# A change to a kernel

A Trainium2 kernel in Tile. Each change is traced through the code before it is run; then its result is given, and at the end why.

## The inputs

From the reference program:

~~~python
D_MODEL = 1024
BATCH = 1
SEQ = 1024
DEPTH = 1
N_MIXERS = 2
N_META = 16
FOX_HEADS = 16
FOX_HEAD_DIM = D_MODEL // FOX_HEADS
FOX_Q_BLOCK = 128
HGRN_EXPAND = 128
HGRN_HEADS = D_MODEL // HGRN_EXPAND
HGRN_DK = HGRN_EXPAND
HGRN_DV = D_MODEL // HGRN_HEADS
HGRN_CHUNK = 64
FFN_HIDDEN = -(-8 * D_MODEL // (3 * 256)) * 256
N_FOX = (DEPTH + N_MIXERS - 1) // N_MIXERS
N_HGRN = DEPTH // N_MIXERS
EPS = 1e-6
kernel_name = "fox_hgrn2_interleaved_meta_trunk"
_drawn_inputs = setup_inputs
def setup_inputs(seed: int = 0) -> dict:
    key = jax.random.key(seed)
    ks = jax.random.split(key, 18)
    D = D_MODEL
    nrm = lambda k, shape, fan: jax.random.normal(k, shape, jnp.float32) * fan ** -0.5
    gain = lambda k, shape: 1.0 + 0.02 * jax.random.normal(k, shape, jnp.float32)
    return {
        "x": jax.random.normal(ks[0], (BATCH, SEQ, D), jnp.float32),
        "meta_tokens": jax.random.normal(ks[1], (N_META, D), jnp.float32),
        "attn_norm": gain(ks[2], (DEPTH, D)),
        "ffn_norm": gain(ks[3], (DEPTH, D)),
        "final_norm": gain(ks[4], (D,)),
        "fox_w_in": nrm(ks[5], (N_FOX, D, 4 * D + FOX_HEADS), D),
        "fox_b_f": jax.random.uniform(ks[6], (N_FOX, FOX_HEADS), jnp.float32, 1.0, 4.0),
        "fox_q_norm": gain(ks[7], (N_FOX, FOX_HEAD_DIM)),
        "fox_k_norm": gain(ks[8], (N_FOX, FOX_HEAD_DIM)),
        "fox_w_out": nrm(ks[9], (N_FOX, D, D), D),
        "hgrn_w_in": nrm(ks[10], (N_HGRN, D, 4 * D), D),
        "hgrn_lower_bounds": 0.1 * jax.random.normal(ks[11], (DEPTH, D), jnp.float32),
        "hgrn_g_norm": gain(ks[12], (N_HGRN, HGRN_DV)),
        "hgrn_w_out": nrm(ks[13], (N_HGRN, D, D), D),
        "ffn_w_in": nrm(ks[14], (DEPTH, D, 2 * FFN_HIDDEN), D),
        "ffn_w_out": nrm(ks[15], (DEPTH, FFN_HIDDEN, D), FFN_HIDDEN),
    }
def setup_inputs(seed=0):
    import zlib
    import numpy as np
    out = dict(_drawn_inputs(seed))
    spreads = {}
    factors = {'meta_tokens': 3.561,
     'attn_norm': 8.0,
     'ffn_norm': 4.117,
     'final_norm': 2.873,
     'fox_q_norm': 8.0,
     'fox_k_norm': 8.0}
    for name, (base, spread) in spreads.items():
        noise = np.random.default_rng([zlib.crc32(name.encode()), seed]).standard_normal(out[name].shape)
        drawn = base * np.exp(spread * noise) if base else spread * noise
        out[name] = __import__('jax').numpy.asarray(drawn.astype(out[name].dtype))
    for name, factor in factors.items():
        out[name] = (out[name] * factor).astype(out[name].dtype)
    return out
~~~

## The kernel

This version passes the check below. Parts that the changes do not touch are left out, as marked.

~~~python
from contextlib import ExitStack
import concourse.bass as bass
import concourse.tile as tile
from concourse import bass_isa, mybir
from concourse._compat import with_exitstack
from concourse.masks import make_identity
F32 = mybir.dt.float32
F32R = mybir.dt.float32r
AF = mybir.ActivationFunctionType
ALU = mybir.AluOpType
AX = mybir.AxisListType
RED_MAX = bass_isa.ReduceOp.max
P = 128
D = 1024
L = 1040
META = 16
NK = 8
NT = 9
HID = 2816
NHT = HID // P
NHP = NHT // 2
EPS = 1e-6
NEG = -1.0e30
FILL = (0, 3, 6, 9)
ACT_SET = "natural_log_exp_and_others"
SILU_SET = "silu_and_others"
def f32v(ap):
    return ap.bitcast(F32)
@with_exitstack
def fox_block(ctx, tc, hT, hN, wqkvg, w0f, w0g, wo, w1, w2, g_attn, g_ffn, g_fin, g_q, g_k, b_f, out):
    nc = tc.nc
    PS = bass.MemoryType.PSUM
    cpool = ctx.enter_context(tc.tile_pool(name="cpool", bufs=1))
    dpool = ctx.enter_context(tc.tile_pool(name="dpool", bufs=1, space=bass.MemoryType.DRAM))
    nc.scalar.preload_act_table_set(ACT_SET)
    ident = cpool.tile([P, P], F32, tag="ident", name="ident")
    make_identity(nc, ident)
    epsb = cpool.tile([P, 1], F32, tag="epsb", name="epsb")
    nc.gpsimd.memset(epsb, EPS)
    gd = dpool.tile([NK, P, D], F32, tag="gd", name="gd")
    ogd = dpool.tile([NK - 1, P, D], F32, tag="ogd", name="ogd")
    rxd = dpool.tile([NT, P], F32, tag="rxd", name="rxd")
    hd = dpool.tile([NK, P, D], F32, tag="hd", name="hd")
    hnd = dpool.tile([4, P, D], F32, tag="hnd", name="hnd")
    gq_d = {
        n: dpool.tile([NHP, P, 512], F32, tag=f"q{n}", name=f"q{n}")
        for n in ("a11", "a12", "a22", "s1", "s2", "s3", "s4")
    }
    def rsqrt_newton(pool, y, v, shape, tag, tmp=None):
        y0, a = tmp or [pool.tile(shape, F32, tag=tag + u, name=tag + u) for u in ("y0", "a")]
        nc.scalar.activation(y0, v, AF.Ln, bias=epsb[: shape[0]], scale=1.0)
        nc.scalar.activation(y0, y0, AF.Exp, bias=0.0, scale=-0.5)
        nc.vector.tensor_tensor(a, y0, y0, ALU.mult)
        nc.vector.scalar_tensor_tensor(a, v, EPS, a, ALU.add, ALU.mult)
        nc.vector.tensor_scalar(a, a, -0.5, 1.5, ALU.mult, ALU.add)
        nc.vector.tensor_tensor(y, a, y0, ALU.mult)
    big = ctx.enter_context(tc.tile_pool(name="big", bufs=1))
    wp = ctx.enter_context(tc.tile_pool(name="wp", bufs=2))
    ap_ = ctx.enter_context(tc.tile_pool(name="ap", bufs=2))
    sm = ctx.enter_context(tc.tile_pool(name="sm", bufs=1))
    ps = ctx.enter_context(tc.tile_pool(name="ps", bufs=2, space=PS))
    BANKS = {'m': 4, 'S': 3, 'O': 1}
    def bank(tag, name):
        return ps.tile([P, 512], F32, tag=tag, name=name, bufs=BANKS[tag])
    gA = big.tile([P, NK], F32, tag="gA", name="gA")
    nc.sync.dma_start(gA, g_attn)
    def stage_w_k(p, k, w):
        n = 400 if p == 0 else 512
        raw = wp.tile([P, 512], F32, tag="wraw", name=f"wraw{p}_{k}", bufs=3)
        if p == 0:
            nc.sync.dma_start(raw[:, :n], w0f[k])
        else:
            nc.sync.dma_start(raw[:, :512], wqkvg[p - 1, k])
        wh = wp.tile([P, 512], F32R, tag="wh", name=f"wh{p}_{k}", bufs=8)
        wl = wp.tile([P, 512], F32R, tag="wl", name=f"wl{p}_{k}", bufs=8)
        nc.scalar.copy(wh[:, :n], raw[:, :n])
        eng = nc.gpsimd if p == 0 else nc.vector
        eng.tensor_tensor(wl[:, :n], raw[:, :n], f32v(wh[:, :n]), ALU.subtract)
        w[0].append(wh)
        w[1].append(wl)
    def stage_w(p):
        w = ([], [])
        for k in range(NK):
            stage_w_k(p, k, w)
        return w
    BUFS = {"sb": 10, "rm": 4, "raw": 4, "tmp": 4, "cmb": 6}
    NARROW = 3
    def t512(tag, name, dt=F32):
        return ap_.tile([P, 512], dt, tag=tag, name=name, bufs=BUFS[tag])
    xhb = big.tile([P, NK, D], F32R, tag="xh", name="xhb")
    xlb = big.tile([P, NK, D], F32R, tag="xl", name="xlb")
    xh = [xhb[:, k] for k in range(NK)]
    xl = [xlb[:, k] for k in range(NK)]
    xtail = big.tile([P, 48 * NK + 80], F32R, tag="xtail", name="xtail")
    nc.gpsimd.memset(f32v(xtail), 0.0)
    xlast = [xtail[:, 48 * k : 48 * k + P] for k in range(NK)]
    one = big.tile([P, 1], F32, tag="one", name="one")
    nc.gpsimd.memset(one, 1.0)
    pss = bank("O", "pss")
    xsum = ap_.tile([P, L], F32, tag="K", name="xsum", bufs=2)
    w0 = ([], [])
    for k in range(NK):
        if k == 0:
            stage_w_k(0, k, w0)
        xr = ap_.tile([P, L], F32, tag="VKV"[k % 3], name=f"xr{k}", bufs=2)
# ... lines 106 to 111 left out
        for cs in (slice(0, 512), slice(512, D)) if k == 0 else (slice(0, D),):
            nc.scalar.mul(xh[k][:, cs], xr[:, cs], g)
            nc.vector.scalar_tensor_tensor(xl[k][:, cs], xr[:, cs], g, f32v(xh[k][:, cs]), ALU.mult, ALU.subtract)
        th, tl = xlast[k][:, 0:16], xlast[k][:, 32:48]
        nc.vector.tensor_scalar(th, xr[:, D:L], g, None, ALU.mult)
        nc.vector.scalar_tensor_tensor(tl, xr[:, D:L], g, f32v(th), ALU.mult, ALU.subtract)
        if k == 0:
            nc.scalar.activation(xsum, xr, AF.Square, bias=0.0, scale=1.0)
        else:
            nc.scalar.activation(xr, xr, AF.Square, bias=0.0, scale=1.0)
            nc.vector.tensor_tensor(xsum, xsum, xr, ALU.add)
    gq = big.tile([P, 1], F32, tag="gq", name="gq")
    gk = big.tile([P, 1], F32, tag="gk", name="gk")
    nc.sync.dma_start(gq, g_q)
    nc.sync.dma_start(gk, g_k)
    gqk = big.tile([P, 1], F32, tag="gqk", name="gqk")
    nc.vector.tensor_scalar(gqk, gq, gk, 0.125, ALU.mult, ALU.mult)
    bfb = big.tile([P, 16], F32, tag="bfb", name="bfb")
    nc.sync.dma_start(bfb, b_f.partition_broadcast(P))
    for j in range(NT):
        cs = slice(D, L) if j == 0 else slice((j - 1) * P, j * P)
        nc.tensor.matmul(pss[: cs.stop - cs.start, j : j + 1], lhsT=xsum[:, cs], rhs=one, start=True, stop=True)
    vx = big.tile([P, NT], F32, tag="vx", name="vx")
    nc.gpsimd.memset(vx, 1.0)
    nc.vector.tensor_scalar(vx[:, 1:], pss[:, 1:NT], 1.0 / D, None, ALU.mult)
    nc.vector.tensor_scalar(vx[:META, 0:1], pss[:META, 0:1], 1.0 / D, None, ALU.mult)
    rx = big.tile([P, NT], F32, tag="rx", name="rx")
    rsqrt_newton(sm, rx, vx, [P, NT], "rx")
    rx2 = big.tile([P, NT], F32, tag="rx2", name="rx2")
    nc.vector.tensor_tensor(rx2, rx, rx, ALU.mult)
    nc.vector.tensor_scalar(rx2, rx2, 1.0 / 64.0, None, ALU.mult)
    fraw = t512("tmp", "fraw")[:, :144].rearrange("p (a b) -> p a b", a=NT)
    nbias = [big.tile([P, NT, 16], F32, tag=f"nb{c}", name=f"nb{c}") for c in range(2)]
    state = {}
    def proj_begin(p):
        st = state[p] = {}
        st["raw"] = [t512("raw", f"raw{p}_{t}").rearrange("p (j c) -> p j c", j=2) for t in range(4)]
        st["raw0"] = ap_.tile([P, P], F32, tag="raw0", name=f"raw0_{p}", bufs=1)
        st["V"] = ap_.tile([P, NT, P], F32, tag="V", name=f"V{p}", bufs=2)
        st["ssq"] = sm.tile([P, NT, 4], F32, tag="ssq", name=f"ssq{p}", bufs=2)
        nc.gpsimd.memset(st["ssq"], 1.0)
    def proj_mm(p, j, k, pj):
        cols = slice(P if j == 0 else 0, 400 if p == 0 else 384)
        wh, wl = (w[k][:, cols] for w in st_w[p])
        o = pj[:, cols]
        if j == 0:
            nc.tensor.matmul(o, lhsT=xlast[k], rhs=wh, start=(k == 0), stop=False)
            nc.tensor.matmul(o, lhsT=xlast[k], rhs=wl, start=False, stop=(k == NK - 1))
        else:
            sl = slice((j - 1) * P, j * P)
            nc.tensor.matmul(o, lhsT=xh[k][:, sl], rhs=wh, start=(k == 0), stop=False)
            nc.tensor.matmul(o, lhsT=xh[k][:, sl], rhs=wl, start=False, stop=False)
            nc.tensor.matmul(o, lhsT=xl[k][:, sl], rhs=wh, start=False, stop=(k == NK - 1))
    def proj_evac(p, j, pj):
        st = state[p]
        q0, heads, m = (P, slice(2, 4), META) if j == 0 else (0, slice(0, 4), P)
        src = pj
        if j == 0:
            n = 400 if p == 0 else 384
            src = t512("tmp", f"last{p}")[:META]
            nc.scalar.copy(src[:, P:n], pj[32:48, P:n])
            nc.vector.tensor_tensor(src[:, P:n], pj[:META, P:n], src[:, P:n], ALU.add)
        if p == 0:
            nc.vector.tensor_copy(fraw[:m, j, :], src[:m, 384:400])
        sq = t512("tmp", f"sq{p}_{j}")
        nc.scalar.activation(sq[:m, q0:256], src[:m, q0:256], AF.Square, bias=0.0, scale=1.0)
        raw = st["raw0"][:m] if j == 0 else st["raw"][(j - 1) // 2][:, (j - 1) % 2]
        nc.scalar.copy(raw, src[:m, q0:256])
        nc.vector.tensor_reduce(
            st["ssq"][:m, j, heads], sq[:m, q0:256].rearrange("p (h d) -> p h d", d=64), AX.X, ALU.add
        )
        if j == 0:
            nc.vector.tensor_scalar(st["V"][:m, 0], src[:m, 256:384], rx[:m, j : j + 1], None, ALU.mult)
        else:
            v = ap_.tile([P, P], F32, tag="vr", name=f"vr{p}_{j}", bufs=3)
            nc.vector.tensor_scalar(v, src[:, 256:384], rx[:, j : j + 1], None, ALU.mult)
            nc.sync.dma_start(st["V"][META:, j - 1], v[: P - META])
            nc.sync.dma_start(st["V"][:META, j], v[P - META :])
    def proj_unit(p, j):
        if j == 0:
            proj_begin(p)
        pj = bank("m", f"pj{p}_{j}")
        for k in range(NK):
            proj_mm(p, j, k, pj)
        proj_evac(p, j, pj)
    def forget_unit():
        z = t512("sb", "fz")[:, :144].rearrange("p (a b) -> p a b", a=NT)
        zm = t512("sb", "fzm")[:META, :16]
        nc.gpsimd.memset(z[:, 0], 30000.0)
        for o, j, n, k in ((zm.unsqueeze(1), slice(0, 1), META, 1), (z[:, 1:], slice(1, NT), P, 8)):
            nc.vector.tensor_tensor(o, fraw[:n, j], rx[:n, j].unsqueeze(2).broadcast_to([n, k, 16]), ALU.mult)
            nc.vector.tensor_tensor(o, o, bfb[:n].unsqueeze(1).broadcast_to([n, k, 16]), ALU.add)
        nc.sync.dma_start(z[P - META :, 0], zm)
        a = t512("sb", "fa")[:, :144].rearrange("p (a b) -> p a b", a=NT)
        nc.scalar.activation(a, z, AF.Abs, bias=0.0, scale=1.0)
        nc.scalar.activation(a, a, AF.Exp, bias=0.0, scale=-1.0)
        nc.scalar.activation(a, a, AF.Ln, bias=1.0, scale=1.0)
        lf = t512("sb", "flf")[:, :160].rearrange("p (a b) -> p a b", b=16)
        nc.gpsimd.memset(lf[:, NT], 0.0)
        nc.vector.scalar_tensor_tensor(lf[:, :NT], z, 0.0, a, ALU.min, ALU.subtract)
        pre = t512("sb", "fpre")[:, :144].rearrange("p (a b) -> p a b", a=NT)
        nc.vector.memset(pre[:, 0], 0.0)
        for j in range(1, NT):
            nc.vector.tensor_tensor(pre[:, j], pre[:, j - 1], lf[:, j - 1], ALU.add)
        ones = t512("sb", "ones")[:, :P]
# ... lines 217 to 233 left out
    def norm_unit(p, b):
        st = state[p]
        js = slice(5 * b, 5 + 4 * b)
        w = 5 - b
        tn = t512("tmp", f"nt{p}_{b}")
        v, r, *tn = (tn[:, 4 * w * q : 4 * w * q + 4 * w].rearrange("p (a b) -> p a b", b=4) for q in range(4))
        nc.vector.tensor_tensor(v, st["ssq"][:, js], rx2[:, js].unsqueeze(2).broadcast_to([P, w, 4]), ALU.mult)
        rsqrt_newton(None, r, v, [P, w, 4], "n", tn)
        nc.vector.tensor_tensor(r, r, rx[:, js].unsqueeze(2).broadcast_to([P, w, 4]), ALU.mult)
        for t in (2 * b, 2 * b + 1):
            o = st["raw"][t].rearrange("p j (h d) -> p (j h) d", h=4)
            rs = slice(1 - b + 2 * (t - 2 * b), 3 - b + 2 * (t - 2 * b))
            rr = r[:, rs].rearrange("p j h -> p (j h)").unsqueeze(2).broadcast_to([P, 8, 64])
            nc.vector.tensor_tensor(o, o, rr, ALU.mult)
        if b == 0:
            o = st["raw0"][:META].rearrange("p (h d) -> p h d", h=2)
            nc.vector.tensor_tensor(o, o, r[:META, 0, 2:4].unsqueeze(2).broadcast_to([META, 2, 64]), ALU.mult)
    def stack_unit(p, b):
        st = state[p]
        if b == 0:
            st["Q"] = [[None, None], [None, None]]
            st["K"] = [ap_.tile([P, L], F32R, tag="K", name=f"K{p}_{e}", bufs=2) for e in range(2)]
        def split(src, w, hi, lo, gain):
            if gain is not None:
                nc.scalar.mul(hi, src[:, :w], gain)
                nc.vector.scalar_tensor_tensor(lo, src[:, :w], gain, f32v(hi), ALU.mult, ALU.subtract)
            else:
                nc.scalar.copy(hi, src[:, :w])
                nc.vector.tensor_tensor(lo, src[:, :w], f32v(hi), ALU.subtract)
        def put_k(parts, pos):
            for e in range(2):
                for u in range(2):
                    nc.sync.dma_start(
                        f32v(st["K"][e][64 * u : 64 * u + 64, pos]), f32v(parts[u][64 * e : 64 * e + 64])
                    )
        def window(which):
            pt = bank("m", f"pt{'qk'[which]}{p}_{b}")
            for i in range(4):
                t = st["raw"][2 * b + i // 2][:, i % 2, which * P : (which + 1) * P]
                nc.tensor.transpose(pt[:, i * P : (i + 1) * P], t, ident)
            return pt
        pt = window(1)
        t = [t512("tmp", f"tk{p}_{b}_{u}", F32R) for u in range(2)]
        split(pt, 512, t[0], t[1], None)
        put_k(t, slice(META + 512 * b, META + 512 * b + 512))
        pt = window(0)
        t = [t512("tmp", f"tq{p}_{b}_{u}", F32R) for u in range(2)]
        split(pt, 512, t[0], t[1], gqk)
        for e in range(2):
            q = st["Q"][e][b] = ap_.tile(
                [P, D], F32R, tag="Q", name=f"Q{p}_{e}_{b}", bufs=4
            ).rearrange("p (u t) -> p u t", u=2)
            for v in range(2):
                for u in range(2):
                    nc.sync.dma_start(f32v(q[64 * v : 64 * v + 64, u]), f32v(t[u][64 * e : 64 * e + 64]))
        if b == 0:
            pt = bank("m", f"ptl{p}")
            nc.tensor.transpose(pt[:, :META], st["raw0"][:META], ident[:META, :META])
            t = [ap_.tile([P, META], F32R, tag=f"tl{u}", name=f"tl{p}_{u}") for u in range(2)]
            split(pt, META, t[0], t[1], None)
            put_k(t, slice(0, META))
    ones = cpool.tile([P, 64], F32, tag="ones", name="ones")
    nc.gpsimd.memset(ones, 1.0)
    def attn_scores(p, e, c):
        st = state[p]
        b = META + 512 * c
        js = [j for j in range(NT) if j * P < b + 512]
        head = 2 * p + e
        q, kk = st["Q"][e][c], st["K"][e]
        sts = []
        rm = t512("rm", f"rm{head}_{c}")
        for j in js:
            s = max(0, j * P - b)
            w = 512 - s
            n = P if w > META else META
            s0 = min(s, 256) if w > META else s
            psx = bank("S", f"S{head}_{c}_{j}")
            nc.tensor.matmul(psx[:n, s0:], lhsT=kk[:, j * P : j * P + n], rhs=q[:, 0, s0:], start=True, stop=False)
            nc.tensor.matmul(psx[:n, s0:], lhsT=kk[:, j * P : j * P + n], rhs=q[:, 1, s0:], start=False, stop=True)
            if w == 512:
                sj = t512("sb", f"sb{head}_{c}_{j}")
            else:
                sj = ap_.tile([P, w], F32, tag=f"S{w}", name=f"sb{head}_{c}_{j}", bufs=NARROW)
            sj = sj[:n]
            nc.scalar.activation(
                sj, psx[:n, s:], AF.Identity, bias=nbias[c][:n, j, head : head + 1], scale=1.0
            )
            t_end = min(512, j * P + P - b)
            if t_end > s:
                nc.gpsimd.affine_select(
                    out=sj[:, : t_end - s], in_=sj[:, : t_end - s], compare_op=ALU.is_ge, fill=NEG,
                    base=b + s - j * P, pattern=[[1, t_end - s]], channel_multiplier=-1,
                )
            sts.append((j, s, n, sj))
        s1, sj1 = sts[1][1], sts[1][3]
        nc.vector.tensor_tensor(rm[:, s1:], sts[0][3][:, s1:], sj1, ALU.max)
        if s1 > 0:
            nc.vector.tensor_copy(rm[:, :s1], sts[0][3][:, :s1])
        for j, s, n, sj in sts[2:]:
            nc.vector.tensor_tensor(rm[:n, s:], rm[:n, s:], sj, ALU.max)
        nc.gpsimd.partition_all_reduce(rm, rm, P, RED_MAX)
        st[e, c] = sts, rm
    def attn_exp(p, e, c):
        sts, mx = state[p][e, c]
        for j, s, n, sj in sts:
            nc.vector.tensor_tensor(sj, sj, mx[:n, s:], ALU.subtract)
            nc.scalar.activation(sj, sj, AF.Exp, bias=0.0, scale=1.0)
    def attn_out(p, c):
        st = state[p]
        po = bank("O", f"O{p}_{c}")
        nt = len(st[0, c][0])
        for i in range(nt):
            for e in range(2):
                j, s, n, sj = st[e, c][0][i]
                r = slice(64 * e, 64 * e + 64)
                nc.tensor.matmul(po[r, s:], lhsT=st["V"][:n, j, r], rhs=sj, start=(i == 0), stop=(i == nt - 1))
        o_t = t512("cmb", f"o{p}_{c}")
        nc.scalar.copy(o_t, po)
        for i in range(1, nt):
            for e in range(2):
                total = st[e, c][0][0][3]
                j, s, n, sj = st[e, c][0][i]
                nc.gpsimd.tensor_tensor(total[:n, s:], total[:n, s:], sj, ALU.add)
        pz = bank("O", f"Z{p}_{c}")
        for e in range(2):
            nc.tensor.matmul(
                pz[64 * e : 64 * e + 64], lhsT=ones, rhs=st[e, c][0][0][3], start=True, stop=True
            )
        s_t = t512("cmb", f"s{p}_{c}")
        nc.scalar.activation(s_t, pz, AF.Ln, bias=0.0, scale=1.0)
        st["o", c] = o_t, s_t
    def gate_unit(p):
        whs, wls = gate0 if p == 0 else st_w[p]
        gs = slice(0, P) if p == 0 else slice(384, 512)
        pgs = [bank("m", f"pg{p}_{hf}") for hf in range(2)]
        for k in range(NK):
            for hf in range(2):
                sl = slice(512 * hf, 512 * hf + 512)
                pg = pgs[hf]
                nc.tensor.matmul(pg, lhsT=whs[k][:, gs], rhs=xh[k][:, sl], start=(k == 0), stop=False)
                nc.tensor.matmul(pg, lhsT=whs[k][:, gs], rhs=xl[k][:, sl], start=False, stop=False)
                nc.tensor.matmul(pg, lhsT=wls[k][:, gs], rhs=xh[k][:, sl], start=False, stop=(k == NK - 1))
        for hf in range(2):
            cs = slice(512 * hf, 512 * hf + 512)
            g = t512("tmp", f"G{p}_{hf}")
            nc.sync.dma_start(g, rxd.rearrange("(o a) b -> o (a b)", o=1)[:, P : P + D][:, cs].partition_broadcast(P))
            nc.vector.tensor_tensor(g, pgs[hf], g, ALU.mult)
            nc.sync.dma_start(gd[p, :, cs], g)
    def combine_load(p, c):
        g = state[p]["g", c] = t512("cmb", f"cg{p}_{c}")
        nc.sync.dma_start(g, gd[p, :, 512 * c : 512 * c + 512])
        a = t512("tmp", f"Ga{p}_{c}")
        nc.scalar.activation(a, g, AF.Abs, bias=0.0, scale=1.0)
        nc.scalar.activation(a, a, AF.Exp, bias=0.0, scale=-1.0)
        nc.scalar.activation(a, a, AF.Ln, bias=1.0, scale=1.0)
        nc.vector.scalar_tensor_tensor(g, g, 0.0, a, ALU.min, ALU.subtract)
    def combine_unit(p, c):
        o_t, s_t = state[p]["o", c]
        g = state[p]["g", c]
        nc.vector.tensor_tensor(g, g, s_t, ALU.subtract)
        nc.scalar.activation(g, g, AF.Exp, bias=0.0, scale=1.0)
        nc.vector.tensor_tensor(o_t, o_t, g, ALU.mult)
        if p + 1 < NK:
            nc.sync.dma_start(ogd[p, :, 512 * c : 512 * c + 512], o_t)
    h1 = []
    def oproj(hf):
        cs = slice(512 * hf, 512 * hf + 512)
        ob = big.tile([P, NK, D], F32R, tag=("xh", "xl")[hf], name=f"ob{hf}")
        def raw_tile(name, src):
            raw = wp.tile([P, 512], F32, tag="wraw", name=name, bufs=3)
            nc.sync.dma_start(raw, src)
            return raw
        def stage_o(k):
            raw = state[k]["o", hf][0] if k == NK - 1 else raw_tile(f"ogr{hf}_{k}", ogd[k, :, cs])
            nc.scalar.copy(ob[:, k, :512], raw)
            nc.vector.tensor_tensor(ob[:, k, 512:1024], raw, f32v(ob[:, k, :512]), ALU.subtract)
        def stage_wo(dc, k):
            raw = raw_tile(f"wor{hf}_{dc}_{k}", wo[k][:, 512 * dc : 512 * dc + 512])
            hi = wp.tile([P, 512], F32R, tag="wh", name=f"woh{hf}_{dc}_{k}", bufs=8)
            lo = wp.tile([P, 512], F32R, tag="wl", name=f"wol{hf}_{dc}_{k}", bufs=8)
            nc.scalar.copy(hi, raw)
            eng = nc.gpsimd if hf == 0 else nc.vector
            eng.tensor_tensor(lo, raw, f32v(hi), ALU.subtract)
            return hi, lo
        def mm(acc, i, k, w, whole=False):
            first = k == 0 or (k == NK - 1 and not whole)
            last = k == NK - 1 or (k == NK - 2 and not whole)
            oh, ol = ob[:, k, i * P : (i + 1) * P], ob[:, k, 512 + i * P : 512 + (i + 1) * P]
            nc.tensor.matmul(acc, lhsT=oh, rhs=w[0], start=first, stop=False)
            nc.tensor.matmul(acc, lhsT=oh, rhs=w[1], start=False, stop=False)
            nc.tensor.matmul(acc, lhsT=ol, rhs=w[0], start=False, stop=last)
        def add(dc, i, acc, src):
            ds_ = slice(512 * dc, 512 * dc + 512)
            nc.vector.tensor_tensor(h1[4 * hf + i][:, ds_], acc, src[:, ds_], ALU.add)
        def acc_tile(n, dc, i):
            return bank("m", f"acc{n}{hf}_{dc}_{i}")
        for dc in range(2 - hf):
            accs = [acc_tile("a", dc, i) for i in range(4)]
            for k in range(NK - 1):
                if dc == 0:
                    stage_o(k)
                w = stage_wo(dc, k)
                for i in range(4):
                    mm(accs[i], i, k, w, hf == 1)
                if k + 2 < NK:
                    yield
            if dc == 0:
                for i in range(4 * hf, 4 * hf + 4):
                    h1.append(ap_.tile([P, D], F32, tag="QQQQVVKK"[i], name=f"h1_{i}", bufs=4 if i < 4 else 2))
                    nc.sync.dma_start(h1[i], hN[META + i * P : META + (i + 1) * P, :])
            if hf == 0:
                for i in range(4):
                    add(dc, i, accs[i], h1[i])
            yield
        stage_o(NK - 1)
        if hf == 1:
            w = stage_wo(0, NK - 1)
            for i in range(4):
                mm(accs[i], i, NK - 1, w, True)
                add(0, i, accs[i], h1[4 + i])
            w = [stage_wo(1, k) for k in range(NK)]
        else:
            w = [stage_wo(dc, NK - 1) for dc in range(2)]
        for i in range(4):
            for dc in range(hf, 2):
                acc = acc_tile("b", dc, i)
                for k in range(NK) if hf == 1 else (NK - 1,):
                    mm(acc, i, k, w[k] if hf == 1 else w[dc], hf == 1)
                add(dc, i, acc, h1[4 * hf + i])
            nc.sync.dma_start(hd[4 * hf + i], h1[4 * hf + i])
            yield i
    st_w = {0: w0}
    g0r = ap_.tile([P, D], F32, tag="Q", name="g0r", bufs=4)
    nc.sync.dma_start(g0r, w0g)
    g0h, g0l = (ap_.tile([P, D], F32R, tag="Q", name=f"g0{u}", bufs=4) for u in "hl")
    nc.scalar.copy(g0h, g0r)
    nc.gpsimd.tensor_tensor(g0l, g0r, f32v(g0h), ALU.subtract)
    gate0 = [[t[:, k * P : (k + 1) * P] for k in range(NK)] for t in (g0h, g0l)]
    proj_begin(0)
    n0 = 7
    pjs = [bank("mmmmSSS"[j], f"pj0_{j}") for j in range(n0)]
    for k in range(NK):
        for j in range(n0):
            proj_mm(0, j, k, pjs[j])
    for j in range(n0):
        proj_evac(0, j, pjs[j])
    for j in range(n0, NT):
        proj_unit(0, j)
    prx = bank("O", "prx")
    nc.tensor.transpose(prx[:NT, :P], rx, ident)
    rxr = t512("tmp", "rxr")[:NT, :P]
    nc.vector.tensor_copy(rxr, prx[:NT, :P])
    nc.sync.dma_start(rxd, rxr)
    first = "N0 N1 F G W T0 T1 S100"
    steady = "X00 S010 P0 P1 P2 P3 C11 X10 S001 P4 N0 P5 L0 O0 X01 S011 P6 P7 P8 N1 T0 C00 X11 S100 G O1 W T1 L1"
    before = "X00 S010 P0 P1 P2 C11 X10 S001 P3 P4 N0 O0 P5 L0 X01 S011 P6 P7 P8 N1 T0 C00 X11 S100 G W T1 O1 L1"
    final = "X00 S010 A03 C11 X10 S001 A03 O0 L0 X01 S011 A05 C00 X11 A07 O1 L1 C01"
    og = [oproj(0), oproj(1)]
    for p in range(-1, NK):
        for op, *a in (first if p < 0 else steady if p + 2 < NK else before if p + 1 < NK else final).split():
            a = [int(x) for x in a]
            if op == "X":
                attn_exp(p, *a)
            elif op == "S":
                if p + a[0] < NK:
                    attn_scores(p + a[0], *a[1:])
            elif op == "P":
                proj_unit(p + 1, *a)
            elif op == "N":
                norm_unit(p + 1, *a)
            elif op == "T":
                stack_unit(p + 1, *a)
            elif op == "F":
                forget_unit()
            elif op == "G":
                gate_unit(p + 1 - int(p + 1 == NK))
            elif op == "W":
                if p + 2 < NK:
                    st_w[p + 2] = stage_w(p + 2)
            elif op == "O":
                attn_out(p, *a)
            elif op == "L":
                combine_load(p, *a)
            elif op == "C":
                if p >= a[0]:
                    combine_unit(p - a[0], a[1])
            elif op == "A":
                for _ in range(a[1]):
                    next(og[a[0]])
    def gain_tiles(name, src):
        tiles = [t512("sb", f"{name}{c}") for c in range(2)]
        for c, t in enumerate(tiles):
            nc.sync.dma_start(t, src[512 * c : 512 * c + 512].partition_broadcast(P))
        return tiles
    gfb = gain_tiles("gf", g_ffn)
    def halves(h):
        return [(c, h[:, 512 * c : 512 * c + 512]) for c in range(2)]
    def inv_rms(i, h, tag):
        ss = sm.tile([P, 2], F32, tag="ss", name=f"{tag}ss{i}")
        for c, hc in halves(h):
            sq = t512("rm", f"{tag}sq{i}_{c}")
            nc.scalar.activation(sq, hc, AF.Square, bias=0.0, scale=1.0, accum_out=ss[:, c : c + 1])
        v = sm.tile([P, 1], F32, tag="sv", name=f"{tag}sv{i}")
        nc.vector.tensor_scalar(v, ss[:, 0:1], ss[:, 1:2], 1.0 / D, ALU.add, ALU.mult)
        r = sm.tile([P, 1], F32, tag="sr", name=f"{tag}sr{i}")
        rsqrt_newton(sm, r, v, [P, 1], "s")
        return r
    def pair_view(t):
        return t.rearrange("p a b -> p (a b)")[:, :8192].rearrange("p (o k u t) -> p o k u t", o=2, k=4, u=2)
    R = {}
    nput = [0]
    def put(name, j, src):
        nput[0] += 1
        tag = "SSSO"[nput[0] % 4]
        pt = bank(tag, f"pt{name}_{j}")
        for q in range(4):
            nc.tensor.transpose(pt[:, q * P : (q + 1) * P], src[:, q * P : (q + 1) * P], ident)
        pv = pt.rearrange("p (q t) -> p q t", q=4)
        for ks, hi, lo in R[name](slice(j * P, (j + 1) * P)):
            nc.scalar.copy(hi, pv[:, ks])
            nc.vector.tensor_tensor(lo, pv[:, ks], f32v(hi), ALU.subtract)
    def whole(v):
        return lambda ts: [(slice(0, 4), v[:, :, 0, ts], v[:, :, 1, ts])]
    def pieces(hi, lo, n):
        return lambda ts: [
            (slice(n * q, n * q + n), h[:, :, ts], l[:, :, ts]) for q, (h, l) in enumerate(zip(hi, lo))
        ]
    RB = {}
    def ffn_norm(i):
        r = inv_rms(i, h1[i], "f")
        for c, h in halves(h1[i]):
            nc.vector.scalar_tensor_tensor(h, h, r, gfb[c], ALU.mult, ALU.mult)
    def ffn_low(i):
        ffn_norm(i)
        nc.sync.dma_start(hnd[i], h1[i])
        for c, h in halves(h1[i]):
            put(("b11", "b21")[c], i, h)
    def ffn_high(i):
        j = i - 4
        low = []
        for c in range(2):
            t = wp.tile([P, 512], F32, tag="wraw", name=f"hl{j}_{c}", bufs=3)
# ... lines 576 to 578 left out
        (_, b12), (_, b22) = halves(h1[i])
        t2 = t512("rm", f"t2_{j}")
        eng = nc.vector if i == 7 else nc.gpsimd
        eng.tensor_tensor(low[0], b12, low[0], ALU.subtract)
        eng.tensor_tensor(t2, b22, low[0], ALU.subtract)
        eng.tensor_tensor(low[1], low[1], t2, ALU.subtract)
        eng.tensor_tensor(b12, b22, b12, ALU.subtract)
        return [("t1", j, low[0]), ("t2", j, t2), ("t4", j, low[1])]
    def ffn_high2(i):
        (_, t3), (_, b22) = halves(h1[i])
        put("b22", i - 4, b22)
        put("t3", i - 4, t3)
    def split(src, name):
        hi = wp.tile([P, 512], F32R, tag="wh", name=f"{name}h", bufs=8)
        lo = wp.tile([P, 512], F32R, tag="wl", name=f"{name}l", bufs=8)
        nc.scalar.copy(hi, src)
        nc.vector.tensor_tensor(lo, src, f32v(hi), ALU.subtract)
        return hi, lo
    def prod(t, n, s, op):
        pp = bank("m", f"f{n}_{t}")
        for k in range(4):
            ks = slice(k * P, (k + 1) * P)
            bh, bl = RB[op](k)
            nc.tensor.matmul(pp, lhsT=s[0][:, ks], rhs=bh, start=(k == 0), stop=False)
            nc.tensor.matmul(pp, lhsT=s[0][:, ks], rhs=bl, start=False, stop=False)
            nc.tensor.matmul(pp, lhsT=s[1][:, ks], rhs=bh, start=False, stop=(k == 3))
        return pp
    tt = nc.vector.tensor_tensor
    def ffn1_early(t):
        x1, c11 = (t512("cmb", f"wa{t}_{c}") for c in range(2))
        for c, r in enumerate((x1, c11)):
            nc.sync.dma_start(r, w1[t, 0, :, 512 * c : 512 * c + 512])
        p1 = prod(t, 1, split(x1, f"a11_{t}"), "b11")
        nc.scalar.copy(x1, p1)
        p2 = prod(t, 2, split(c11, f"a12_{t}"), "b21")
        tt(c11, p2, x1, ALU.add)
        return x1, c11
    def ffn1_load(t):
        av = ap_.tile([P, 2, 512], F32, tag="V", name=f"av{t}", bufs=2)
        a11 = t512("rm", f"a11r{t}")
        ak = ap_.tile([P, 2, 512], F32, tag="K", name=f"ak{t}", bufs=2)
        nc.sync.dma_start(a11, w1[t, 0, :, :512])
        nc.sync.dma_start(av, w1[t, 1].rearrange("p (a b) -> p a b", a=2))
        nc.sync.dma_start(ak[:, 0], w1[t, 0, :, 512:])
        return a11, av, ak
    def ffn1(t, raw, early):
# ... lines 625 to 627 left out
        s1 = t512("rm", f"s1_{t}")
# ... lines 629 to 641 left out
        u2 = wp.tile([P, 512], F32, tag="wraw", name=f"u2_{t}", bufs=3)
# ... lines 643 to 661 left out
        nc.scalar.activation(u2, u2, AF.Silu, bias=0.0, scale=1.0)
# ... lines 663 to 668 left out
        def put_out(n, v):
            nc.sync.dma_start(gq_d[n][h], v)
# ... lines 671 to 687 left out
    bb = pair_view(big.tile([P, NK, D], F32R, tag="xh", name="bb"))
    tq = [
        ap_.tile([P, D], F32R, tag="Q", name=f"t4_{n}", bufs=4).rearrange("p (k t) -> p k t", k=2) for n in range(4)
# ... lines 691 to 702 left out
    bc = pair_view(big.tile([P, NK, D], F32R, tag="xl", name="bc"))
# ... lines 704 to 713 left out
    early = {t: ffn1_early(t) for t in order1[:3]}
    raw = ffn1_load(order1[0])
    made = {}
    for n, t in enumerate(order1):
        nxt = ffn1_load(order1[n + 1]) if n + 1 < NHT else None
        made[t] = ffn1(t, raw, early.get(t))
        raw = nxt
        if t >= NHP:
            hidden_sums(t - NHP, *made[t - NHP], *made[t])
    tc.keep_in_program_order(nc.scalar.preload_act_table_set(ACT_SET))
    spare = {}
    def block(tag, name):
        if tag in ("V", "K"):
            if not spare.get(tag):
                t = ap_.tile([P, 2, 512], F32, tag=tag, name=name, bufs=2)
                spare[tag] = [t[:, 0], t[:, 1]]
            return spare[tag].pop(0)
        return t512(tag, name)
    w11 = [block(g, f"w11_{h}") for h, g in enumerate(["raw"] * 4 + ["tmp"] * 4 + ["V"] * 3)]
    w21 = [block(g, f"w21_{h}") for h, g in enumerate(["sb"] * 8 + ["K"] * 3)]
    wide = {
        g: big.tile([P, 16, 512], F32, tag=g, name=f"w2{g}")[:, :, :512] for g in ("xh", "xl")
    }
    w12, w22 = ([wide[g][:, h] for h in range(NHP)] for g in ("xh", "xl"))
    x1 = [t512("cmb", f"x1q{i}") for i in range(4)]
    u3 = [wide["xl"][:, NHP + i] for i in range(4)]
    c11, p5 = (
        [v for n in range(2) for v in (lambda t: (t[:, 0], t[:, 1]))(
            ap_.tile([P, 2, 512], F32, tag="Q", name=f"{m}_{n}", bufs=4))]
# ... lines 743 to 748 left out
    def load_w(blocks, o, d):
        def go(h):
            def load():
                nc.sync.dma_start(blocks[h], w2[h + NHP * o, :, 512 * d : 512 * d + 512])
            if queued:
                with tc.issue_after(queued[-1].ins):
                    load()
            else:
                load()
        return go
    nprod = [0]
    def banks(name):
        nprod[0] += 1
        tags = ("SSSO", "mmmm")[nprod[0] % 2]
        return [bank(g, f"y{name}_{n}") for n, g in enumerate(tags)]
    def left(name, h):
        g = t512("rm", f"g{name}_{h}")
        queued.append(nc.sync.dma_start(g, gq_d[name][h]))
        return split(g, f"g{name}_{h}")
    def mm(o, i, h, g, w):
        sl = slice(i * P, (i + 1) * P)
        nc.tensor.matmul(o, lhsT=g[0][:, sl], rhs=w[0], start=(h == 0), stop=False)
        nc.tensor.matmul(o, lhsT=g[0][:, sl], rhs=w[1], start=False, stop=False)
        nc.tensor.matmul(o, lhsT=g[1][:, sl], rhs=w[0], start=False, stop=(h == NHP - 1))
    def prod2(name, n, blocks, upto=NHP, ahead=None, after=None):
        py = banks(n)
        for h in range(upto):
            g = left(name, h)
            if ahead is not None:
                ahead(h)
            w = split(blocks[h], f"w{n}_{h}")
            for i in range(4):
                mm(py[i], i, h, g, w)
            if after is not None:
                after(h)
        return py
    wt = nc.gpsimd.tensor_tensor
    rt = nc.gpsimd.tensor_tensor
    def residual(dst, i, c):
        t = wp.tile([P, 512], F32, tag="wraw", name=f"hr{i}_{c}", bufs=3)
        nc.sync.dma_start(t, hd[i, :, 512 * c : 512 * c + 512])
        rt(dst, dst, t, ALU.add)
    def square_sum(ss, c, h, name):
        sq = t512("rm", name)
        nc.scalar.activation(sq, h, AF.Square, bias=0.0, scale=1.0, accum_out=ss[:, c : c + 1])
    def sums(i, n):
        shape = [P, NT, 4] if n > 1 else [P, 8]
        t = sm.tile(shape, F32, tag="ssq" if n > 1 else ("ss", "sv", "sr", "sy0")[i], name=f"oss{i}{n}", bufs=2 if n > 1 else 1)
        if n > 1:
            t = t.rearrange("p a b -> p (a b)")
        return t
    def inv(ss, n):
        v, r, *tmp = (ss[:, (2 + q) * n : (3 + q) * n] for q in range(4))
        nc.vector.tensor_tensor(v, ss[:, :n], ss[:, n : 2 * n], ALU.add)
        nc.vector.tensor_scalar(v, v, 1.0 / D, None, ALU.mult)
        rsqrt_newton(None, r, v, [P, n], "", tmp)
        return r
    def finish(i, c, h, other, r):
        nc.vector.scalar_tensor_tensor(h, h, r, gob[c], ALU.mult, ALU.mult)
        nc.scalar.mul(other, other, r)
        for d, t in ((c, h), (1 - c, other)):
            nc.sync.dma_start(out[i * P : (i + 1) * P, 512 * d : 512 * d + 512], t)
    first = load_w(w11, 0, 0)
    second = load_w(w21, 1, 0)
    for h in range(2):
        first(h)
    def load_first(h):
        if h + 2 < NHP:
            first(h + 2)
        second(h)
# ... lines 819 to 825 left out
    def to_t1(h):
        wt(w11[h], w12[h], w11[h], ALU.subtract)
        load_w(w22, 1, 1)(h)
# ... lines 829 to 831 left out
    def to_t23(h):
        wt(w11[h], w22[h], w11[h], ALU.subtract)
        wt(w12[h], w22[h], w12[h], ALU.subtract)
# ... lines 835 to 838 left out
    def to_t4(h):
        wt(w21[h], w21[h], w11[h], ALU.subtract)
# ... lines 841 to 852 left out
    TM = 8
    y = prod2("a22", 4, w21, upto=NHP - TM)
    gs, ws = [], []
    his = big.tile([P, 16, 512], F32R, tag="xh", name="t4h")[:, :, :512]
# ... lines 857 to 860 left out
        hi = his[:, n]
# ... lines 862 to 883 left out
def kernel(**inputs):
# ... lines 885 to 915 left out
    aps = {
        n: nc.dram_tensor(n, a.shape, mybir.dt.from_np(a.dtype), kind="ExternalInput").ap()
        for n, a in arrays.items()
    }
    out = nc.dram_tensor("out", (D, D), F32, kind="ExternalOutput").ap()
# ... lines 921 to 925 left out
~~~

## The check

Each version is built for the chip and then run in the instruction-level simulator with its race detector on. The run must end, and the outputs must be finite and agree with the reference within bounds. A version can fail by a data race, a semaphore race, a deadlock, NaN or inf, wrong values, a read of memory that it has not written, or a refusal by the build. The simulator fills memory that was never written with NaN and refuses most reads of bytes that still belong to an earlier tile. Tile gives a tile its slot at its first write; tiles of one tag take their slots in the order in which the code first writes them, while other ready work may be reordered; a deadlock over slots is found when the kernel is built.

## Change 1, to the kernel above

~~~diff
--- before.py
+++ after.py
@@ -1,7 +1,7 @@
 from contextlib import ExitStack
 import concourse.bass as bass
 import concourse.tile as tile
-from concourse import bass_isa, mybir
+from concourse import mybir
 from concourse._compat import with_exitstack
 from concourse.masks import make_identity
 F32 = mybir.dt.float32
@@ -9,7 +9,6 @@
 AF = mybir.ActivationFunctionType
 ALU = mybir.AluOpType
 AX = mybir.AxisListType
-RED_MAX = bass_isa.ReduceOp.max
 P = 128
 D = 1024
 L = 1040
@@ -59,7 +58,7 @@
     ap_ = ctx.enter_context(tc.tile_pool(name="ap", bufs=2))
     sm = ctx.enter_context(tc.tile_pool(name="sm", bufs=1))
     ps = ctx.enter_context(tc.tile_pool(name="ps", bufs=2, space=PS))
-    BANKS = {'m': 4, 'S': 3, 'O': 1}
+    BANKS = {'m': 4, 'S': 2, 'M': 1, 'O': 1}
     def bank(tag, name):
         return ps.tile([P, 512], F32, tag=tag, name=name, bufs=BANKS[tag])
     gA = big.tile([P, NK], F32, tag="gA", name="gA")
@@ -143,6 +142,7 @@
     fraw = t512("tmp", "fraw")[:, :144].rearrange("p (a b) -> p a b", a=NT)
     nbias = [big.tile([P, NT, 16], F32, tag=f"nb{c}", name=f"nb{c}") for c in range(2)]
     state = {}
+    last_mm = [None]
     def proj_begin(p):
         st = state[p] = {}
         st["raw"] = [t512("raw", f"raw{p}_{t}").rearrange("p (j c) -> p j c", j=2) for t in range(4)]
@@ -161,7 +161,7 @@
             sl = slice((j - 1) * P, j * P)
             nc.tensor.matmul(o, lhsT=xh[k][:, sl], rhs=wh, start=(k == 0), stop=False)
             nc.tensor.matmul(o, lhsT=xh[k][:, sl], rhs=wl, start=False, stop=False)
-            nc.tensor.matmul(o, lhsT=xl[k][:, sl], rhs=wh, start=False, stop=(k == NK - 1))
+            last_mm[0] = nc.tensor.matmul(o, lhsT=xl[k][:, sl], rhs=wh, start=False, stop=(k == NK - 1))
     def proj_evac(p, j, pj):
         st = state[p]
         q0, heads, m = (P, slice(2, 4), META) if j == 0 else (0, slice(0, 4), P)
@@ -292,8 +292,6 @@
             t = [ap_.tile([P, META], F32R, tag=f"tl{u}", name=f"tl{p}_{u}") for u in range(2)]
             split(pt, META, t[0], t[1], None)
             put_k(t, slice(0, META))
-    ones = cpool.tile([P, 64], F32, tag="ones", name="ones")
-    nc.gpsimd.memset(ones, 1.0)
     def attn_scores(p, e, c):
         st = state[p]
         b = META + 512 * c
@@ -331,8 +329,19 @@
             nc.vector.tensor_copy(rm[:, :s1], sts[0][3][:, :s1])
         for j, s, n, sj in sts[2:]:
             nc.vector.tensor_tensor(rm[:n, s:], rm[:n, s:], sj, ALU.max)
-        nc.gpsimd.partition_all_reduce(rm, rm, P, RED_MAX)
         st[e, c] = sts, rm
+    def attn_max(p, e, c):
+        st = state[p]
+        sts, rm = st[e, c]
+        pm = bank("M", f"pm{p}_{e}_{c}")
+        for i in range(4):
+            nc.tensor.transpose(pm[:, i * P : (i + 1) * P], rm[:, i * P : (i + 1) * P], ident)
+        mc = sm.tile([P, 4], F32, tag="mc", name=f"mc{p}_{e}_{c}", bufs=2)
+        nc.vector.tensor_reduce(mc, pm.rearrange("p (i k) -> p i k", i=4), AX.X, ALU.max)
+        pb = bank("M", f"pb{p}_{e}_{c}")
+        for i in range(4):
+            nc.tensor.transpose(pb[:, i * P : (i + 1) * P], mc[:, i : i + 1].broadcast_to([P, P]), ident)
+        st[e, c] = sts, pb
     def attn_exp(p, e, c):
         sts, mx = state[p][e, c]
         for j, s, n, sj in sts:
@@ -354,14 +363,18 @@
                 total = st[e, c][0][0][3]
                 j, s, n, sj = st[e, c][0][i]
                 nc.gpsimd.tensor_tensor(total[:n, s:], total[:n, s:], sj, ALU.add)
-        pz = bank("O", f"Z{p}_{c}")
-        for e in range(2):
-            nc.tensor.matmul(
-                pz[64 * e : 64 * e + 64], lhsT=ones, rhs=st[e, c][0][0][3], start=True, stop=True
-            )
+        st["o", c] = o_t
+    def attn_sum(p, c):
+        st = state[p]
+        pz = bank("S", f"Z{p}_{c}")
+        with tc.issue_after(last_mm[0].ins):
+            for e in range(2):
+                nc.tensor.matmul(
+                    pz[64 * e : 64 * e + 64], lhsT=one.broadcast_to([P, 64]), rhs=st[e, c][0][0][3], start=True, stop=True
+                )
         s_t = t512("cmb", f"s{p}_{c}")
         nc.scalar.activation(s_t, pz, AF.Ln, bias=0.0, scale=1.0)
-        st["o", c] = o_t, s_t
+        st["o", c] = st["o", c], s_t
     def gate_unit(p):
         whs, wls = gate0 if p == 0 else st_w[p]
         gs = slice(0, P) if p == 0 else slice(384, 512)
@@ -412,8 +425,7 @@
             hi = wp.tile([P, 512], F32R, tag="wh", name=f"woh{hf}_{dc}_{k}", bufs=8)
             lo = wp.tile([P, 512], F32R, tag="wl", name=f"wol{hf}_{dc}_{k}", bufs=8)
             nc.scalar.copy(hi, raw)
-            eng = nc.gpsimd if hf == 0 else nc.vector
-            eng.tensor_tensor(lo, raw, f32v(hi), ALU.subtract)
+            nc.vector.tensor_tensor(lo, raw, f32v(hi), ALU.subtract)
             return hi, lo
         def mm(acc, i, k, w, whole=False):
             first = k == 0 or (k == NK - 1 and not whole)
@@ -421,7 +433,7 @@
             oh, ol = ob[:, k, i * P : (i + 1) * P], ob[:, k, 512 + i * P : 512 + (i + 1) * P]
             nc.tensor.matmul(acc, lhsT=oh, rhs=w[0], start=first, stop=False)
             nc.tensor.matmul(acc, lhsT=oh, rhs=w[1], start=False, stop=False)
-            nc.tensor.matmul(acc, lhsT=ol, rhs=w[0], start=False, stop=last)
+            last_mm[0] = nc.tensor.matmul(acc, lhsT=ol, rhs=w[0], start=False, stop=last)
         def add(dc, i, acc, src):
             ds_ = slice(512 * dc, 512 * dc + 512)
             nc.vector.tensor_tensor(h1[4 * hf + i][:, ds_], acc, src[:, ds_], ALU.add)
@@ -471,7 +483,7 @@
     gate0 = [[t[:, k * P : (k + 1) * P] for k in range(NK)] for t in (g0h, g0l)]
     proj_begin(0)
     n0 = 7
-    pjs = [bank("mmmmSSS"[j], f"pj0_{j}") for j in range(n0)]
+    pjs = [bank("mmmmSSM"[j], f"pj0_{j}") for j in range(n0)]
     for k in range(NK):
         for j in range(n0):
             proj_mm(0, j, k, pjs[j])
@@ -485,9 +497,9 @@
     nc.vector.tensor_copy(rxr, prx[:NT, :P])
     nc.sync.dma_start(rxd, rxr)
     first = "N0 N1 F G W T0 T1 S100"
-    steady = "X00 S010 P0 P1 P2 P3 C11 X10 S001 P4 N0 P5 L0 O0 X01 S011 P6 P7 P8 N1 T0 C00 X11 S100 G O1 W T1 L1"
-    before = "X00 S010 P0 P1 P2 C11 X10 S001 P3 P4 N0 O0 P5 L0 X01 S011 P6 P7 P8 N1 T0 C00 X11 S100 G W T1 O1 L1"
-    final = "X00 S010 A03 C11 X10 S001 A03 O0 L0 X01 S011 A05 C00 X11 A07 O1 L1 C01"
+    steady = "M00 X00 S010 P0 P1 Z11 P2 P3 C11 M10 X10 S001 P4 N0 P5 L0 O0 M01 X01 S011 P6 P7 P8 Z00 N1 T0 C00 M11 X11 S100 G O1 W T1 L1"
+    before = "M00 X00 S010 P0 P1 Z11 P2 C11 M10 X10 S001 P3 P4 N0 O0 P5 L0 M01 X01 S011 P6 P7 P8 Z00 N1 T0 C00 M11 X11 S100 G W T1 O1 L1"
+    final = "M00 X00 S010 A03 Z11 C11 M10 X10 S001 A03 O0 L0 M01 X01 S011 A05 Z00 C00 M11 X11 A07 O1 L1 Z01 C01"
     og = [oproj(0), oproj(1)]
     for p in range(-1, NK):
         for op, *a in (first if p < 0 else steady if p + 2 < NK else before if p + 1 < NK else final).split():
@@ -499,6 +511,11 @@
                     attn_scores(p + a[0], *a[1:])
             elif op == "P":
                 proj_unit(p + 1, *a)
+            elif op == "M":
+                attn_max(p, *a)
+            elif op == "Z":
+                if p >= a[0]:
+                    attn_sum(p - a[0], a[1])
             elif op == "N":
                 norm_unit(p + 1, *a)
             elif op == "T":
@@ -544,7 +561,7 @@
     nput = [0]
     def put(name, j, src):
         nput[0] += 1
-        tag = "SSSO"[nput[0] % 4]
+        tag = "SSMO"[nput[0] % 4]
         pt = bank(tag, f"pt{name}_{j}")
         for q in range(4):
             nc.tensor.transpose(pt[:, q * P : (q + 1) * P], src[:, q * P : (q + 1) * P], ident)
@@ -759,7 +776,7 @@
     nprod = [0]
     def banks(name):
         nprod[0] += 1
-        tags = ("SSSO", "mmmm")[nprod[0] % 2]
+        tags = ("SSMO", "mmmm")[nprod[0] % 2]
         return [bank(g, f"y{name}_{n}") for n, g in enumerate(tags)]
     def left(name, h):
         g = t512("rm", f"g{name}_{h}")
~~~

### Trace

1. The hunks, in order.
- The `bass_isa` import and `RED_MAX` go.
- `BANKS` becomes m 4, S 2, M 1, O 1.
- `last_mm` is a new one-item list, set in `proj_mm` and in `mm` of `oproj`.
- The [P, 64] tile `ones` goes.
- `attn_scores` loses `partition_all_reduce`. The new `attn_max` uses tag M twice and tag `mc` (bufs 2), and stores `pb` as the maximum.
- `attn_out` loses the `pz` matmuls. The new `attn_sum` does them in a bank of tag S under `tc.issue_after(last_mm[0].ins)`.
- The `lo` subtract of `stage_wo` is always on the Vector engine.
- `pjs`, `put` and `banks` replace one S by M.
- The schedule strings gain M and Z steps, and the loop dispatches them.

2. PSUM space: 4 + 2 + 1 + 1 = 8 banks, each tile [P, 512] fp32 = 2 KiB. The Trainium skill's PSUM page gives 8 banks per partition, so the pool fits exactly. `"mmmmSSM"` asks for 4 m, 2 S and 1 M, which all exist. `"SSMO"` likewise takes one M and one O.

3. Does `attn_max` compute the same maximum? `rm` is written whole: for c=0, b=16, the second tile has s1=112, so columns 112 to 511 come from the max and 0 to 111 from the copy. Each `pm` block is `rm` transposed, with queries on partitions. `tensor_reduce` over the last axis gives `mc[t, i]`. Transposing `mc[:, i : i + 1].broadcast_to([P, P])` puts `mc[t, i]` in every row m at column i*128+t. So `pb` is the per-query maximum on all partitions, as before. The -1e30 fills are finite and survive the transpose.

4. Are the operands legal? `nc.vector.tensor_tensor(sj, sj, mx[:n, s:], ALU.subtract)` has one SBUF and one PSUM input; the PSUM page allows a single PSUM tensor input. GpSimd no longer touches the maximum, so it meets no PSUM operand. The stationary operands with step 0 keep partitions in dim 0. `one` is written by `nc.gpsimd.memset(one, 1.0)` and has its own tag in `big`, so it stays live. `forget_unit` makes its own `ones`; its omitted lines are not judged.

5. Could tag M, with one slot, lock up? `pb` needs `pm` released, which follows the reduce, and the reduce does not need `pb`. The next `pm` waits for the subtracts of X on the previous `pb`; in every string M and X of one pair stand next to each other. Nothing X needs comes from a later M. This closes.

6. Are names ready in order? M00 at trip p reads what S100 stored at trip p-1; M10 follows S010, M01 follows S001, M11 follows S011. `st["o", c]` is a bare tile after O and a pair after Z. C00 follows Z00, C11 follows Z11, C01 follows Z01. For `stage_o(NK - 1)` of `oproj(0)`, the generator yields 14 times before it; A03, A03 and A05 take 11, so it is reached in A07, after Z00. `last_mm` is set by the projections long before the first Z. No fault here.

7. What does moving the `pz` matmul do to lifetimes? The matmul reads `st[e, c][0][0][3]`, the j=0 score tile, which is also `total`. That tile is from `t512("sb", ...)` with 10 slots. Formerly its last reader was in O. Now it is in Z, and in `steady` the order is: S001, ..., O0, M01, X01, S011, P6, P7, P8, Z00. So the c=0 totals outlive the scores of S011 in program order.

8. The count of `sb` at trip p=0. A tile is `sb` only if w == 512.
- c=0, b=16: only j=0 has s=0, so one tile per head: S100 of trip -1 gives 1, S010 gives 1.
- c=1, b=528: s = max(0, 128j - 528) is 0 for j=0 to 4, so five tiles per head. S001 gives 5.
- S011 wants 5 more.
Live when S011 begins: 2 totals of c=0, waiting for Z00, plus 5 of S001, which are read by `attn_out(p, 1)` in O1. That is 7 of 10. S011 gets slots for j=0, 1, 2; j=3 is the eleventh tile. In the former code the two c=0 totals could go at O0, and 5 + 5 = 10 fitted.

9. Can the eleventh be freed by other ready work? The S001 tiles need O1. O1 at c=1 also reads `st[1, 1]`, the S011 tiles, and even the release of one S001 j tile would need the e=0 matmuls and adds. Those belong to bank `O` and could be reordered ahead, so a closer look is due. A non-total S001 tile is released after its matmul and its gpsimd add; of the exps, their operands need only that of (0, 1). But `po` accumulates e=0 and e=1 in turn, i outermost. Bank O is free after O0's copy, and `po` for O1 is the next O tile.

10. This needs sharpening. The former code has a similar case: S100 wants an `sb` slot while 10 are live, and O1 frees one later in program order, so waiting on later work is not itself fatal. The question is whether the later work is tied to the blocked one. Slots of the two totals: they are freed by Z00, and `pz = bank("S", ...)`. Tag S has 2 slots, first written in code order. S011 writes nine S banks (j=0 to 8) before Z00's. Bank j=3 is read by the `activation` into the blocked `sb` tile, so it is not released; j=4 takes the second slot; j=5 waits. `pz` comes after j=8. So Z00 waits for S011 and S011 waits for Z00.

11. The other exit is O1 ahead of S011. To free an S001 tile, its e=0 matmul must run. For i=0 the total is held until Z11 of the next trip. For i=1 the order within O1 puts `po` e=1, i=0 earlier, and that reads the S011 j=0 tile after its exp. That exp subtracts `pb` of M11, which needs `rm`, the maximum over all nine S011 tiles, hence j=3. The e=0 add at i=1 into `total` writes the tile which e=0's i=0 matmul reads, and it is possible on data grounds alone. However, two tiles are short (12 against 10), and S100, G and `P` work stand before O1. Such a rescue would require the scheduler to run half of an O1 ahead of blocked scores.

12. The remaining places: `stage_wo` on the Vector engine only changes engine. Z11 stands before S001, when `sb` holds at most 4 tiles, so it is harmless. `issue_after` adds an edge to P8's last matmul, which does not need S011.

13. Weighing: the maximum path, banks and names hold. The one fault is the `sb` demand of 12 against 10 slots, with the release held by Z00 behind S011 in tag S. It is met in the first steady trip, when slots are assigned at build. The forecast is a deadlock found at build; the only doubt is the reordering in step 11.

Verdict before the run: it deadlocks (chance of passing: 13 in 100).

### Result

The version deadlocked.

~~~text
DeadlockException: Deadlock detected!
Tile S1_1_5_1323 (needed by I-1324, InstMatmult from kernel.py::309) is waiting for a slot of tag 'S' of pool 'ps' (bufs=2); all of that tag's slots are held by S1_1_3_1310, S1_1_4_1315.
Tile sb1_1_3_1313 (needed by I-1314, InstActivation from kernel.py::316) is waiting for a slot of tag 'sb' of pool 'ap' (bufs=10); all of that tag's slots are held by sb0_0_0_825, sb0_1_0_1093, sb0_1_1_1098, sb0_1_2_1103, sb0_1_3_1108, sb0_1_4_1113, sb1_0_0_893, sb1_1_0_1298, sb1_1_1_1303, sb1_1_2_1308.
Tile ssq4_3710 (needed by I-3711, InstMemset from kernel.py::152) is waiting for a slot of tag 'ssq' of pool 'sm' (bufs=2); all of that tag's slots are held by ssq2_1858, ssq3_2784.
Tile K1_1_1479 (needed by I-1491, InstDMACopy from kernel.py::266) is waiting for a slot of tag 'K' of pool 'ap' (bufs=2); all of that tag's slots are held by K0_1_746, K1_0_1478.
Tile wh3_0_2625 (needed by I-2627, InstTensorCopy from kernel.py::75) is waiting for a slot of tag 'wh' of pool 'wp' (bufs=8); all of that tag's slots are held by wh2_0_1699, wh2_1_1705, wh2_2_1711, wh2_3_1717, wh2_4_1723, wh2_5_1729, wh2_6_1735, wh2_7_1741.
Tile tq1_1_0_1763 (needed by I-1765, InstActivation from kernel.py::258) is waiting for a slot of tag 'tmp' of pool 'ap' (bufs=4); all of that tag's slots are held by tk1_0_0_1485, tk1_0_1_1486, tk1_1_0_1750, tk1_1_1_1751.
Tile wraw3_3_2641 (needed by I-2642, InstDMACopy from kernel.py::72) is waiting for a slot of tag 'wraw' of pool 'wp' (bufs=3); all of that tag's slots are held by wraw3_0_2623, wraw3_1_2629, wraw3_2_2635.
Tile pj2_3_1956 (needed by I-1957, InstMatmult from kernel.py::162) is waiting for a slot of tag 'm' of pool 'ps' (bufs=4); all of that tag's slots are held by pj2_0_1860, pj2_1_1885, pj2_2_1923, ptq1_1_1758.
If the tiles on a line above must be live at the same time, raise bufs= for their tag or give some of them another tag.
  line 938, in kernel: with tile.TileContext(nc, schedule_with_timeline_sim=True) as tc:
~~~

## Trying a fix

Steps 8 and 10 found this: sb1_1_3 lacks a tenth-plus-one `sb` slot, totals sb1_0_0_893 and sb0_0_0_825 await Z00, and S1_1_3, S1_1_4 hold both `S` banks before Z00's `pz`. Z00 must precede S011; changing `pz`'s tag leaves `final`'s A05 edge, which needs S011.

~~~diff
--- before.py
+++ after.py
@@ -498,7 +498,7 @@
     nc.sync.dma_start(rxd, rxr)
     first = "N0 N1 F G W T0 T1 S100"
-    steady = "M00 X00 S010 P0 P1 Z11 P2 P3 C11 M10 X10 S001 P4 N0 P5 L0 O0 M01 X01 S011 P6 P7 P8 Z00 N1 T0 C00 M11 X11 S100 G O1 W T1 L1"
-    before = "M00 X00 S010 P0 P1 Z11 P2 C11 M10 X10 S001 P3 P4 N0 O0 P5 L0 M01 X01 S011 P6 P7 P8 Z00 N1 T0 C00 M11 X11 S100 G W T1 O1 L1"
-    final = "M00 X00 S010 A03 Z11 C11 M10 X10 S001 A03 O0 L0 M01 X01 S011 A05 Z00 C00 M11 X11 A07 O1 L1 Z01 C01"
+    steady = "M00 X00 S010 P0 P1 Z11 P2 P3 C11 M10 X10 S001 P4 N0 P5 L0 O0 M01 X01 Z00 S011 P6 P7 P8 N1 T0 C00 M11 X11 S100 G O1 W T1 L1"
+    before = "M00 X00 S010 P0 P1 Z11 P2 C11 M10 X10 S001 P3 P4 N0 O0 P5 L0 M01 X01 Z00 S011 P6 P7 P8 N1 T0 C00 M11 X11 S100 G W T1 O1 L1"
+    final = "M00 X00 S010 A03 Z11 C11 M10 X10 S001 A03 O0 L0 M01 X01 Z00 S011 A05 C00 M11 X11 A07 O1 L1 Z01 C01"
     og = [oproj(0), oproj(1)]
     for p in range(-1, NK):
~~~

With Z00 first, its bank precedes S011's in tag `S`, both c=0 totals go, and 5 + 5 fill the ten `sb` slots. Its `issue_after` edge then points to P5, or to the second A03 in `final`, neither of which needs S011. No space is added. S100 still waits for adds of O1, as in the former kernel, but O1 needs no `S` bank. Left-out uses of the banks and a later fault remain possible, so passing is likely but not certain. Chance of passing: 83 in 100.

The patched version passed the check.

The run confirms that putting `Z00` before `S011` removes the deadlock; the patched version was not run on a chip. This cures the fault, and gives up delaying the c=0 sums past `P6 P7 P8`, or past `A05` in `final`. The three strings were changed together, so none is proven alone. "Z00 must precede S011" is too strong: twelve `sb` slots would also break the cycle, though no run shows that they fit.

## Why change 1 failed

Tiles of one tag are first written in code order, as the stated check has it, so a tile whose first write is the last use of a slot of one tag must not queue, in another tag, behind work that can go on only with that slot. Here the write of `pz` is the last read of the c=0 totals. Before the change the `pz` matmuls stood in `attn_out`, in a bank of tag O, ahead of `S011` and outside the queue of tag S.

On a chip. The build stops while the instructions are being ordered, so no program exists and nothing reaches a chip.

The trace in hindsight. Steps 8 and 10 decided it, and they hold. The doubt in step 11, half of O1 run ahead of the blocked scores, is settled for the failing version: the message still lists all five S001 tiles as holders.

Step 12 is too narrow. It names P8 for the `issue_after` edge, but in `final` the edge at the old place of Z00 goes to a matmul of A05. That matmul waits for banks of tag m, which are freed by adds into `h1` tiles in the four Q slots, and S011 still reads the Q tile in one of those slots. The patched version puts Z00 ahead of A05 as well. Step 4 left the omitted lines of `forget_unit` unjudged, and nothing turned on them.

To carry over. When the last reader of a pooled tile is moved later in a schedule, recount that tag's live tiles at the work it now follows, and check whether the reader waits behind that same work, through the tag of the tile that it writes or through an added edge such as `issue_after`.
